# A change to a kernel

A Trainium2 kernel in raw Bass. Each change is traced through the code before it is run; then its result is given, and at the end why.

## The inputs

From the reference program:

~~~python
D_MODEL = 1024
BATCH = 1
SEQ = 1024
DEPTH = 1
DEC_BATCH = 8
DEC_SEQ = 16
PAST_LEN = 256
CHUNK = 64
EPS = 1e-6
NEG_INF = -1e30
N_HEADS_A = 8
N_KV_A = 2
GROUP_A = N_HEADS_A // N_KV_A
HEAD_DIM_A = 64
WINDOW = 128
WIN_CHUNKS = WINDOW // CHUNK
BAND = (WIN_CHUNKS + 1) * CHUNK
N_HEADS_B = 4
DK_B = 128
DV_B = 256
Q_A = N_HEADS_A * HEAD_DIM_A
KV_A = N_KV_A * HEAD_DIM_A
Q_B = N_HEADS_B * DK_B
V_B = N_HEADS_B * DV_B
D_IN = Q_A + 2 * KV_A + 2 * Q_B + 2 * V_B + 2 * D_MODEL
SPLITS = (Q_A,
          Q_A + KV_A,
          Q_A + 2 * KV_A,
          Q_A + 2 * KV_A + Q_B,
          Q_A + 2 * KV_A + 2 * Q_B,
          Q_A + 2 * KV_A + 2 * Q_B + V_B,
          Q_A + 2 * KV_A + 2 * Q_B + 2 * V_B)
N_KEYS = 128
N_EXPERTS = N_KEYS * N_KEYS
PEER_HEADS = 8
PEER_QDIM = 256
PEER_HALF = PEER_QDIM // 2
PEER_TOPK = 16
PEER_BLOCK = 128
kernel_name = 'streaming_swa_retention_peer_step'
_drawn_inputs = setup_inputs
def setup_inputs(seed: int = 0) -> dict:
    key = jax.random.key(seed)
    ks = jax.random.split(key, 20)
    f32 = jnp.float32
    def nrm(k, shape, scale):
        return jax.random.normal(k, shape, f32) * scale
    return {
        'x_prompt': nrm(ks[0], (BATCH, SEQ, D_MODEL), 1.0),
        'x_sample': nrm(ks[1], (DEC_BATCH, DEC_SEQ, D_MODEL), 1.0),
        'cache_swa_k': nrm(ks[2], (DEPTH, DEC_BATCH, WINDOW, N_KV_A, HEAD_DIM_A), 1.0),
        'cache_swa_v': nrm(ks[3], (DEPTH, DEC_BATCH, WINDOW, N_KV_A, HEAD_DIM_A), 1.0),
        'state_ret': nrm(ks[4], (DEPTH, DEC_BATCH, N_HEADS_B, DK_B, DV_B), 0.5),
        'norm_mix': 1.0 + nrm(ks[5], (DEPTH, D_MODEL), 0.01),
        'w_in': nrm(ks[6], (DEPTH, D_MODEL, D_IN), D_MODEL ** -0.5),
        'b_gate': nrm(ks[7], (DEPTH, 2 * D_MODEL), 0.02),
        'attn_sinks': nrm(ks[8], (DEPTH, N_HEADS_A), 0.5),
        'w_branch_a': nrm(ks[9], (DEPTH, Q_A, D_MODEL), Q_A ** -0.5),
        'w_branch_b': nrm(ks[10], (DEPTH, V_B, D_MODEL), V_B ** -0.5),
        'w_out': nrm(ks[11], (DEPTH, D_MODEL, D_MODEL), D_MODEL ** -0.5),
        'norm_ffn': 1.0 + nrm(ks[12], (DEPTH, D_MODEL), 0.01),
        'peer_w_q': nrm(ks[13], (DEPTH, D_MODEL, PEER_HEADS * PEER_QDIM), D_MODEL ** -0.5),
        'peer_sub_k1': nrm(ks[14], (DEPTH, N_KEYS, PEER_HALF), PEER_HALF ** -0.5),
        'peer_sub_k2': nrm(ks[15], (DEPTH, N_KEYS, PEER_HALF), PEER_HALF ** -0.5),
        'peer_u': nrm(ks[16], (DEPTH, N_EXPERTS, D_MODEL), D_MODEL ** -0.5),
        'peer_v': nrm(ks[17], (DEPTH, N_EXPERTS, D_MODEL), PEER_HEADS ** -0.5),
        'norm_final': 1.0 + nrm(ks[18], (D_MODEL,), 0.01),
    }
def setup_inputs(seed=0):
    import zlib
    import numpy as np
    out = dict(_drawn_inputs(seed))
    spreads = {}
    factors = {'norm_mix': 3.317,
     'b_gate': 5.9,
     'attn_sinks': 33.064,
     'norm_ffn': 12.088,
     'norm_final': 33.398}
    for name, (base, spread) in spreads.items():
        noise = np.random.default_rng([zlib.crc32(name.encode()), seed]).standard_normal(out[name].shape)
        drawn = base * np.exp(spread * noise) if base else spread * noise
        out[name] = jnp.asarray(drawn.astype(out[name].dtype))
    for name, factor in factors.items():
        out[name] = (out[name] * factor).astype(out[name].dtype)
    return out
~~~

## The kernel

This version passes the check below. Parts that the changes do not touch are left out, as marked.

~~~python
import math
from contextlib import ExitStack
import concourse.bass as bass
import numpy as np
from concourse import mybir
P = 128
D = 1024
KT = D // P
SEQ, DEC_B, DEC_S = 1024, 8, 16
NB = 1 + SEQ // P
CHUNK, WINDOW, EPS, NEG = 64, 128, 1e-6, -1e30
HA, KV, GRP, HD = 8, 2, 4, 64
HB, DK, DV = 4, 128, 256
QA, KA, VA, QB, KB, VB, RG, GA, GB, D_IN = (0, 512, 640, 768, 1280, 1792, 2816, 3840, 4864, 5888)
WT = 16
WC = D_IN // WT
NKEY, PH, TOPK = 128, 8, 16
# ... lines 18 to 24 stand in the diff
LOG_DECAY = [math.log1p(-(2.0 ** (-5.0 - h))) for h in range(HB)]
f32 = mybir.dt.float32
u32 = mybir.dt.uint32
# ... lines 28 to 30 left out
def shape_tables():
    q = np.arange(P)[:, None].astype(np.float64)
    slopes = 2.0 ** -(np.arange(HA) + 1.0)
# ... lines 34 to 36 left out
    alibi = np.where(seen[:, None, :], -slopes[None, :, None] * dist[:, None, :], NEG)
    row = np.arange(P)
    ks = np.arange(WINDOW + DEC_S)[None, :]
    alibi_s = -slopes[row // DEC_S][:, None] * np.abs(WINDOW + (row % DEC_S)[:, None] - ks)
# ... lines 41 to 70 left out
def trunk_kernel(nc, t, o):
    V, S, G, T = nc.vector, nc.scalar, nc.gpsimd, nc.tensor
    ctx = ExitStack()
    with ctx:
        def sb(stack, name, shape, dt=f32):
            return stack.enter_context(nc.sbuf_tensor(name, shape, dt))
        def sem(name):
            return ctx.enter_context(nc.semaphore(name))
# ... lines 79 to 85 left out
        uv_d = dram("uv_d", (NEXP, 2 * D))
# ... lines 87 to 90 left out
        def bank(b, n=1):
            return ps[:, b:b + n, :].rearrange("p b n -> p (b n)")
# ... lines 93 to 102 left out
        def pool_table(g, lo, hi):
            for part in range(lo, hi):
                if part >= 2:
                    g.wait_ge(s_uv[part % 2], 32 * (part // 2))
                    g.sem_inc(s_pool, 1)
                g.dma_start(uv_d[part * P:(part + 1) * P, 0:D], rows(t["peer_u"], part)).then_inc(s_uv[part % 2], 16)
# ... lines 109 to 121 stand in the diff
                @block.sync
                def _(sp):
                    sp.dma_start(gm[:], t["norm_mix"]).then_inc(s_g, 16)
                    sp.dma_start(xg0[:], t["x_t"][:, 0:2 * P].rearrange("(k p) n -> p k n", p=P)).then_inc(s_xt, 16)
                    for p in range(WT // 2):
# ... lines 127 to 131 left out
                        sp.dma_start(w0[:, p % 2].rearrange("p j k c -> p j (k c)"),
                                     t["w_in"][2 * p * P:(2 * p + 2) * P, :].rearrange("(j p) c -> p j c", p=P)).then_inc(s_w[p % 2], 16)
                    for q in range(4):
                        sp.wait_ge(s_zact, 2 * (WT // 4) * (q + 1))
                        cols = slice(q * (WT // 4) * WC, (q + 1) * (WT // 4) * WC)
# ... lines 137 to 144 left out
                def _(act):
# ... lines 146 to 153 left out
                    for n in range(WT):
                        for b in range(2):
                            m = 2 * n + b
                            act.wait_ge(s_mm, m + 1)
                            S.activation((Z1 if b else Z)[:, n * WC:(n + 1) * WC], ps[:, m % AB, 0:WC], ACT.Copy, scale=rstd[:, b:b + 1]).then_inc(s_zact, 1)
# ... lines 159 to 169 left out
                def _(pe):
                    pe.wait_ge(s_xg, KT)
                    for n in range(WT):
# ... lines 173 to 175 left out
                        for b in range(2):
# ... lines 177 to 179 left out
                            for k in range(KT):
                                mm = T.matmul(ps[:, m % AB, 0:WC], xg0[:, k, b * P:(b + 1) * P], w0[:, p % 2, n % 2, k, :],
                                              start=(k == 0), stop=(k == KT - 1))
                            mm.then_inc(s_mm, 1)
        names = ("z1 z1b zq z2 xld t1 qkv scores sm_s sm_m sm_mx sm_d exp den rden prob pt ptc oat "
                 "oatc st atm ro kvp stn stats var rs rstd yn silu ysil yt ytc ga gates ya yb "
                 "mixb mix mixt mixtc wo x1 ssq2 ms2 sq2 r2 h2 x1st h2st kdec").split()
        s = {n: sem("b_" + n) for n in names}
        s_bw, s_bt, s_cache, s_stl, s_sto = sem("b_weights"), sem("b_tables"), sem("b_cache"), sem("b_state_in"), sem("b_state_out")
        s_copy, s_mask, s_wb, s_fin = sem("b_cache_copy"), sem("b_sample_tables"), sem("b_wb_wo"), sem("b_final_rows")
# ... lines 190 to 192 left out
        def rest_of_table(sp, lo, hi):
            for part in range(lo, hi):
                sp.dma_start(uv_d[part * P:(part + 1) * P, 0:D], rows(t["peer_u"], part)).then_inc(s_uvs, 16)
                sp.dma_start(uv_d[part * P:(part + 1) * P, D:], rows(t["peer_v"], part)).then_inc(s_uvs, 16)
# ... lines 197 to 209 stand in the diff
            HO = sb(b_, "HO_s", [P, D])
            sb(b_, "keys_rest", [P, DEC_B * (WINDOW + DEC_S) - D])
            vc = sb(b_, "vc", [P, DEC_B, P])
            vn = sb(b_, "vn", [DEC_S, DEC_B, P])
            qbd = sb(b_, "qbd", [P, DEC_B, P])
            alibi_s = sb(b_, "alibi_s", [P, WINDOW + DEC_S])
            intra_s = sb(b_, "intra_s", [P, HB, P])
# ... lines 217 to 227 stand in the diff
            def load_mixers(sp, blk, half):
                sp.dma_start(mixers[half], rows(z_d[:, 0:RG], blk)).then_inc(s["z1b" if half else "z1"], 16)
            def wait_mixers(eng, blk, half):
                eng.wait_ge(s["z1b" if half else "z1"], 8 * (blk - half) + 16)
            def load_gates(sp, blk):
                sp.dma_start(gates, rows(z_d[:, RG:], blk)).then_inc(s["z2"], 16)
            def load_rows(sp, blk):
                sp.dma_start(X[:], rows(t["x"], blk)).then_inc(s["xld"], 16)
            def store_rows(sp, blk):
                sp.wait_ge(s["x1"], blk + 1)
                sp.dma_start(rows(x1_d, blk), X[:]).then_inc(s["x1st"], 16)
# ... lines 239 to 267 left out
            def pe_output(pe, blk):
# ... lines 269 to 272 left out
                mm.then_inc(s["wo"], 1)
# ... lines 274 to 286 left out
            def act_sigmoids(act, blk):
                act.wait_ge(s["ga"], blk + 1)
                S.activation(z(GA, 2 * D), z(GA, 2 * D), ACT.Sigmoid).then_inc(s["gates"], 1)
            def act_gated(act, blk):
# ... lines 291 to 293 left out
                S.activation(yT[:].rearrange("p k n -> p (k n)"), bank(6, 2), ACT.Copy).then_inc(s["ytc"], 1)
            def act_mix(act, blk):
                act.wait_ge(s["mixt"], blk + 1)
                S.activation(yT[:].rearrange("p k n -> p (k n)"), bank(4, 2), ACT.Copy).then_inc(s["mixtc"], 1)
            def act_deviation(act, blk):
                act.wait_ge(s["var"], blk + 1)
                S.activation(sdv[:], sdv[:], ACT.Sqrt).then_inc(s["rs"], 1)
            def act_square2(act, blk):
                act.wait_ge(s["x1"], blk + 1)
                S.activation(HO[:], X[:], ACT.Square, accum_out=sm2[:, 0:1]).then_inc(s["ssq2"], 1)
            def act_root2(act, blk):
                act.wait_ge(s["ms2"], blk + 1)
                S.activation(sm2[:, 2:3], sm2[:, 1:2], ACT.Sqrt).then_inc(s["sq2"], 1)
            def dve_softmax(v, blk, width, sinks, step):
                pr = Pr[:, :, 0:width]
                v.wait_ge(s["sm_s"], blk + 1)
                V.tensor_reduce(mx[:], pr, op=ALU.max, axis=AX.X).then_inc(s["sm_m"], 1)
                v.wait_ge(s["sm_m"], blk + 1)
                V.tensor_tensor(mx[:], mx[:], sinks, ALU.max).then_inc(s["sm_mx"], 1)
                v.wait_ge(s["sm_mx"], blk + 1)
                V.tensor_scalar(ngm[:], mx[:], -1.0, None, ALU.mult)
                V.tensor_tensor(es[:], sinks, mx[:], ALU.subtract).then_inc(s["sm_d"], 1)
            def dve_probs(v, blk, width, scaled):
                pr = Pr[:, :, 0:width]
                v.wait_ge(s["exp"], blk + 1)
                V.tensor_tensor(rs[:], rs[:], es[:], ALU.add).then_inc(s["den"], 1)
                v.wait_ge(s["den"], blk + 1)
                V.reciprocal(rs[:], rs[:]).then_inc(s["rden"], 1)
                v.wait_ge(s["rden"], blk + 1)
                if scaled:
                    V.tensor_tensor(pr, pr, rs[:].unsqueeze(2).to_broadcast([P, HA, width]), ALU.mult).then_inc(s["prob"], 1)
            def dve_retention_norm(v, blk, b0, step):
# ... lines 326 to 332 left out
                q.then_inc(s["stats"], 1)
                v.wait_ge(s["stats"], blk + 1)
                V.tensor_scalar(sdv[:], mv[:, :, 1], EPS, None, ALU.add).then_inc(s["var"], 1)
                v.wait_ge(s["rs"], blk + 1)
                V.reciprocal(sdv[:], sdv[:]).then_inc(s["rstd"], 1)
# ... lines 338 to 341 left out
                q.then_inc(s["yn"], 1)
            def dve_gate(v, blk):
                v.wait_ge(s["yn"], blk + 1)
                v.wait_ge(s["silu"], blk + 1)
                V.tensor_tensor(z(RG, D), z(RG, D), yn[:].rearrange("p h n -> p (h n)"), ALU.mult).then_inc(s["ysil"], 1)
            def dve_biases(v, blk):
                v.wait_ge(s["z2"], 16 * blk + 16)
                V.tensor_tensor(z(GA, 2 * D), z(GA, 2 * D), bg[:], ALU.add).then_inc(s["ga"], 1)
            def dve_merge(v, blk):
                v.wait_ge(s["gates"], blk + 1)
# ... lines 352 to 368 left out
            with nc.Block() as block:
# ... lines 370 to 406 left out
                def _(g):
                    g.wait_ge(s_wb, 16)
# ... lines 409 to 411 left out
                def _(pe):
# ... lines 413 to 434 left out
                    pe.wait_ge(s["atm"], 1)
# ... lines 436 to 444 left out
                    for h in range(HB):
                        if h == 1:
                            pe_gated_transposes(pe, 0)
                            pe.wait_ge(s_bw, 16 * 4)
                            pe.wait_ge(s_wb, 16)
# ... lines 450 to 456 left out
                    pe.wait_ge(s_wb, 32)
                    pe_output(pe, 0)
                @block.scalar
                def _(act):
# ... lines 461 to 463 left out
                    S.activation(kcT[:, :, WINDOW:], ps[:, 3, 0:P].rearrange("p (b n) -> p b n", b=DEC_B), ACT.Copy).then_inc(s["qkv"], 1)
                    S.activation(kbT[:].rearrange("p h n -> p (h n)"), bank(2), ACT.Copy).then_inc(s["qkv"], 1)
                    act_exps(act, 0, WINDOW + DEC_S)
                    act.wait_ge(s["pt"], 1)
                    S.activation(PT[:, :, 0, :], bank(0, 2).rearrange("p (b n) -> p b n", b=DEC_B), ACT.Copy).then_inc(s["ptc"], 1)
# ... lines 469 to 475 left out
                def _(v):
                    V.memset(qbd[:], 0.0).then_inc(s_zero, 1)
                    V.memset(qm[:], 0.0).then_inc(s_zero, 1)
# ... lines 479 to 483 left out
                    V.tensor_copy(qbT[:].rearrange("p h n -> p (h n)"), bank(1)).then_inc(s_qbd, 1)
# ... lines 485 to 487 left out
                    V.tensor_tensor(diag, bank(1).rearrange("p (h b n) -> p h b n", h=HB, b=DEC_B),
                                    into_s[:].rearrange("p h (b n) -> p h b n", b=DEC_B), ALU.mult).then_inc(s_qm, 1)
# ... lines 490 to 503 left out
                    V.tensor_copy(PT[0:DEC_S, :, 1, :], ps[0:DEC_S, 2:4, :].rearrange("p c (b n) -> p (c b) n", n=P)).then_inc(s["ptc"], 1)
                    v.wait_ge(s["oat"], 1)
                    V.tensor_copy(oaT[:].rearrange("p j n -> p (j n)"), bank(4)).then_inc(s["oatc"], 1)
                    v.wait_ge(s["st"], 1)
                    V.tensor_tensor(atm[:].rearrange("p h n -> p (h n)"), bank(6), intra_s[:].rearrange("p h n -> p (h n)"), ALU.mult).then_inc(s["atm"], 1)
# ... lines 509 to 518 left out
        def pe_block(pe, blk, half, merge):
# ... lines 520 to 527 left out
            pe_scores_b(pe, blk, 4)
            if merge:
                pe_gated_transposes(pe, blk - 1)
# ... lines 531 to 537 stand in the diff
                mm = T.transpose(ps[:, n // 4, (n % 4) * P:(n % 4 + 1) * P], Pr[:, n // 2, (n % 2) * P:(n % 2 + 1) * P], ident[:])
            mm.then_inc(s["pt"], 1)
            if merge:
                pe_mix_transposes(pe, blk - 1)
            pe.wait_ge(s["ptc"], 2 * blk + 2)
            for kv in range(KV):
                for j in range(GRP):
                    for c in range(2):
                        mm = T.matmul(ps[HD * kv:HD * kv + HD, 0, j * P:(j + 1) * P], va[:, c, HD * kv:HD * kv + HD],
                                      PT[:, GRP * kv + j, c, :], start=(c == 0), stop=(c == 1))
            mm.then_inc(s["oat"], 1)
            for h in range(HB):
                d = ps[:, 2 + h // 2, (h % 2) * DV:(h % 2 + 1) * DV]
                T.matmul(d, atm[:, h, :], z(VB + h * DV, DV, half), start=True, stop=False)
                mm = T.matmul(d, qdT[:, h, :], st[:, h, :], start=False, stop=True)
# ... lines 553 to 560 left out
            pe.wait_ge(s["yn"], blk + 1)
        def act_block(act, blk, half, merge):
            act.wait_ge(s["t1"], blk + 1)
            S.activation(qaT[:].rearrange("p h n -> p (h n)"), bank(0), ACT.Copy)
            S.activation(kbT[:].rearrange("p h n -> p (h n)"), bank(2), ACT.Copy).then_inc(s["qkv"], 1)
# ... lines 566 to 577 left out
            for g in range(2):
                S.activation(PT[:, 4 * g:4 * g + 4].rearrange("p h c n -> p (h c n)"), bank(2 * g, 2), ACT.Copy).then_inc(s["ptc"], 1)
# ... lines 580 to 582 left out
            S.activation(oaT[:].rearrange("p j n -> p (j n)"), bank(0), ACT.Copy).then_inc(s["oatc"], 1)
# ... lines 584 to 587 left out
        def dve_block(v, blk, half, merge):
# ... lines 589 to 614 left out
            V.scalar_tensor_tensor(Pr[:, :, 0:P], sc[:, :, 0:P], HD ** -0.5, alibi_c[:] if blk == 1 else alibi[:, :, 0:P], ALU.mult, ALU.add).then_inc(s["sm_s"], 1)
            v.wait_ge(s["st"], blk + 1)
            V.tensor_tensor(atm[:].rearrange("p h n -> p (h n)"), bank(4), intra[:].rearrange("p h n -> p (h n)"), ALU.mult).then_inc(s["atm"], 1)
# ... lines 618 to 641 left out
        def z(lo, n, half=0):
            if lo < VB:
                return zqk[:, lo:lo + n]
            return zv[:, half, lo - VB:lo - VB + n] if lo < RG else gates[:, lo - RG:lo - RG + n]
        def load_keys_part(sp, blk):
            sp.dma_start(zqk[:], rows(z_d[:, 0:VB], blk)).then_inc(s["zq"], 16)
        def load_values_part(sp, blk):
            sp.dma_start(zv[:, blk % 2], rows(z_d[:, VB:RG], blk)).then_inc(s[HALF[blk % 2]], 16)
# ... lines 650 to 652 left out
        def load_gates(sp, blk):
            sp.dma_start(gates[:], rows(z_d[:, RG:], blk)).then_inc(s["z2"], 16)
        def load_tables(sp):
            sp.dma_start(outd[:], t["out_dec"]).then_inc(s_tab, 16)
            sp.dma_start(into[:].rearrange("p h n -> p (h n)"), t["into"]).then_inc(s_tab, 16)
            sp.dma_start(alibi[:].rearrange("p h n -> p (h n)"), t["alibi"]).then_inc(s_mask, 16)
            sp.dma_start(intra[:].rearrange("p h n -> p (h n)"), t["intra"]).then_inc(s_mask, 16)
            sp.dma_start(sink[:], t["sinks"].to_broadcast([P, HA])).then_inc(s_mask, 16)
# ... lines 661 to 675 stand in the diff
                ("mx", [HA]), ("ngm", [HA]), ("es", [HA]), ("rs", [HA]), ("stats", [HB, 6]), ("mv", [HB, 2]), ("sdv", [HB]))]
        def score_buffers(b_, tag):
            return [sb(b_, n + tag, [P] + shape) for n, shape in (
# ... lines 679 to 686 stand in the diff
            sp.wait_ge(s["ya"], blk + 1)
            for k in range(chunks):
                sp.dma_start(wq[:, k], t["peer_w_q"][k * P:(k + 1) * P, :]).then_inc(s_cw, 16)
# ... lines 690 to 698 stand in the diff
        va = sb(mid, "va", [P, 2, P])
        IXD1 = sb(mid, "IXD1", [P, NK], u32)
        GD1 = sb(mid, "GD1", [P, NK])
# ... lines 702 to 705 left out
        UG = NK // PH
        ORDER = [("u", 0)] + [x for g in range(1, PH) for x in (("u", g), ("v", g - 1))] + [("v", PH - 1)]
        ORDER1 = [("u", 0), ("u", 1), ("v", 0), ("u", 2), ("v", 1), ("v", 2)]
        USES, USES1 = 2 * NK // RING, 2 * AHEAD // RING
        def key_buffers(stack, tag):
            return [sb(stack, n + tag, [P] + shape) for n, shape in (
                ("kt", [2, NKEY]), ("H", [D]), ("hT", [KT, P]), ("SC", [16, NKEY]))]
# ... lines 713 to 749 left out
        def act_keys_second(act, blk):
# ... lines 751 to 756 left out
            S.activation((SC1 if blk else SC)[:].rearrange("p k n -> p (k n)"), bank(4, 4), ACT.Copy).then_inc(c["v1"], 1)
# ... lines 758 to 760 left out
        def act_gelu(act, blk, grp):
            act.wait_ge(d["act"], PH * blk + grp + 1)
# ... lines 763 to 800 left out
        def dve_keys(part, v, blk, step):
# ... lines 802 to 824 left out
            elif part == 5:
                step.did(V.tensor_copy(IF[:], II[:]))
                V.tensor_tensor(CA[:].rearrange("p h (i j) -> p h i j", i=TOPK),
                                VV[:, 0::2, :].unsqueeze(3).to_broadcast([P, PH, TOPK, TOPK]),
                                VV[:, 1::2, :].unsqueeze(2).to_broadcast([P, PH, TOPK, TOPK]), ALU.add).then_inc(c["cand"], 1)
# ... lines 830 to 835 left out
            elif part == 10:
                dve_places(BP, BV, CA, 8, PH).then_inc(c["b2"], 1)
            elif part == 11:
                v.wait_ge(d["gtc"], blk + 1)
                V.tensor_tensor(GT[:], BV[:], BV[:, :, 0:1].to_broadcast([P, PH, TOPK]), ALU.subtract).then_inc(c["gd"], 1)
# ... lines 841 to 852 left out
            elif part == 18:
                V.scalar_tensor_tensor(I12[:, 0, :], I12[:, 0, :], float(NKEY), I12[:, 1, :], ALU.mult, ALU.add).then_inc(c["idxf"], 1)
                v.wait_ge(c["idxf"], blk + 1)
                V.tensor_copy(IX[:], I12[:, 0, :]).then_inc(c["idx"], 1)
            elif part == 19:
                v.wait_ge(c["ge"], blk + 1)
                V.tensor_reduce(GS[:], GT[:], op=ALU.add, axis=AX.X).then_inc(c["gsum"], 1)
# ... lines 860 to 862 left out
                V.tensor_tensor(GT[:], GT[:], GS[:].unsqueeze(2).to_broadcast([P, PH, TOPK]), ALU.mult).then_inc(c["gate"], 1)
# ... lines 864 to 872 left out
        def dve_experts(v, blk, more):
# ... lines 874 to 877 left out
            for n in range(2 * NK):
# ... lines 879 to 884 left out
                if kind == "v" and n % UG == 0:
                    cols = slice(grp * UG, (grp + 1) * UG)
                    v.wait_ge(d["gelu"], PH * blk + grp + 1)
                    V.tensor_tensor(WG[:, cols], GE[:, cols], GD[:, cols], ALU.mult).then_inc(d["wgt"], 1)
                    v.wait_ge(d["wgt"], PH * blk + grp + 1)
# ... lines 890 to 894 left out
                row = ring[:, n % RING, :]
# ... lines 896 to 902 left out
                elif k < 2:
                    V.tensor_scalar(ACC[:, k], row, WG[:, k:k + 1], None, ALU.mult).then_inc(d["freed"], 1)
                else:
                    v.wait_ge(d["freed"], 2 * NK * blk + RING + n - 1)
                    V.scalar_tensor_tensor(ACC[:, k % 2], row, WG[:, k:k + 1], ACC[:, k % 2], ALU.mult, ALU.add).then_inc(d["freed"], 1)
# ... lines 908 to 911 left out
            V.tensor_tensor(ACC[:, 0], ACC[:, 0], X1[:], ALU.add).then_inc(d["y"], 1)
# ... lines 913 to 915 left out
        def dve_out(v, blk):
# ... lines 917 to 919 left out
            V.scalar_tensor_tensor(X1[:], ACC[:, 0], m4[:, 3:4], nf[:], ALU.mult, ALU.mult).then_inc(d["yo"], 1)
        def dve_experts_ahead(v):
# ... lines 922 to 924 left out
            for n in range(2 * AHEAD):
# ... lines 926 to 931 left out
                if kind == "v" and n % UG == 0:
                    cols = slice(grp * UG, (grp + 1) * UG)
                    v.wait_ge(d["gelu"], PH + grp + 1)
                    V.tensor_tensor(WG[:, cols], GE[:, cols], GD1[:, cols], ALU.mult).then_inc(d["wgt"], 1)
                    v.wait_ge(d["wgt"], PH + grp + 1)
                row = ring[:, n % RING, :]
                v.wait_ge(s_ring[n % RING], USES * 16 + 16 * (n // RING + 1))
                if kind == "u":
                    V.tensor_tensor_reduce(out=row, in0=row, in1=H2A, scale=1.0, scalar=0.0, op0=ALU.mult,
# ... lines 941 to 944 left out
                elif k == 0:
                    V.tensor_scalar(ACCA, row, WG[:, k:k + 1], None, ALU.mult).then_inc(d["freed"], 1)
                else:
                    v.wait_ge(d["freed"], base + n)
                    V.scalar_tensor_tensor(ACCA, row, WG[:, k:k + 1], ACCA, ALU.mult, ALU.add).then_inc(d["freed"], 1)
        early = ctx.enter_context(ExitStack())
        kt, H, hT, SC = key_buffers(early, "_s")
        q_ = ctx.enter_context(ExitStack())
# ... lines 953 to 959 stand in the diff
            stats = rows64[:, spare + 4 * HA:spare + 4 * HA + 6 * HB].rearrange("p (h n) -> p h n", h=HB)
# ... lines 961 to 967 stand in the diff
                pass
            with nc.Block() as block:
                @block.sync
                def _(sp):
# ... lines 972 to 974 left out
                    load_gates(sp, 1)
                    load_gains(sp)
# ... lines 977 to 996 stand in the diff
                    pe_keys_rows(pe, 0)
                    pe_output(pe, 1)
# ... lines 999 to 1023 left out
                    dve_merge(v, 1)
                    dve_residual(v, 1)
                    dve_norm2(v, 1)
# ... lines 1027 to 1033 stand in the diff
            IXD = sb(m, "IXD_s", [P, NK], u32)
            GD = sb(m, "GD_s", [P, NK])
            ring = rows64[:].rearrange("p (r n) -> p r n", r=RING)
# ... lines 1037 to 1043 stand in the diff
            GATES_AT, GATES1_AT, GELUS1_AT, NORM_AT, GAIN_AT = 4, 56, (89, 96, 102), 86, 3
            def gelu_at(n):
                return (n - 9) // 10 if 9 <= n < 9 + 10 * PH and (n - 9) % 10 == 0 else None
            with nc.Block() as block:
                @block.sync
                def _(sp):
                    sp.dma_start(H[:], rows(h2_d, 1)).then_inc(c["hld"], 16)
                    sp.dma_start(io[:], t["iota16"]).then_inc(s_cw, 16)
                    for k in range(KT):
                        sp.dma_start(xg[:, k, :], t["x_t"][k * P:(k + 1) * P, 2 * P:]).then_inc(s_xt, 16)
# ... lines 1054 to 1058 left out
                    sp.dma_start(X1[:], rows(x1_d, 0)).then_inc(d["x1"], 16)
                    for tile in range(2, WT):
# ... lines 1061 to 1063 left out
                        sp.wait_ge(s_mm, 2 * WT + PB * (tile - 1))
# ... lines 1065 to 1067 left out
                    sp.dma_start(rows(o["y"], 0), X1[:]).then_inc(d["yst"], 16)
# ... lines 1069 to 1088 left out
                def _(act):
# ... lines 1090 to 1093 left out
                    for n in range(WT * PB):
# ... lines 1095 to 1110 left out
                        S.activation(zo[:, tile % 2, b, :], ps[:, n % AB, 0:WC], ACT.Copy, scale=rstd[:, b + 2:b + 3]).then_inc(s_zact, 1)
                        if b == PB - 1:
                            act.wait_ge(s_zact, 2 * WT + AB + n + 1)
                            act.dma_start(z_t[:, :, tile * WC:(tile + 1) * WC], zo[:, tile % 2]).then_inc(s_zst[tile % 2], 16)
# ... lines 1115 to 1117 left out
                def _(v):
# ... lines 1119 to 1124 left out
                    for part in range(PARTS):
                        if part == GAIN_AT:
                            v.wait_ge(s_xt, 16 + 16 * KT)
                            for k in range(KT):
                                V.tensor_scalar(xg[:, k, :], xg[:, k, :], gm[:, k:k + 1], None, ALU.mult).then_inc(s_xg, 1)
# ... lines 1130 to 1149 left out
        PG, PTS = 3, 4
# ... lines 1151 to 1154 left out
        RS = 8
        GK = 2
        GR, DR = 8, 4
# ... lines 1158 to 1183 left out
        def dve_search(part, v, blk, step):
# ... lines 1185 to 1209 left out
            elif part == 10:
                step.did(V.tensor_copy(IF[:], II[:]))
                V.tensor_tensor(CA[:].rearrange("p h (i j) -> p h i j", i=TOPK),
                                VV[:, 0::2, :].unsqueeze(3).to_broadcast([P, PH, TOPK, TOPK]),
                                VV[:, 1::2, :].unsqueeze(2).to_broadcast([P, PH, TOPK, TOPK]), ALU.add).then_inc(c["cand"], 1)
# ... lines 1215 to 1220 left out
            elif part == 15:
                dve_places(BP, BV, CA, 8, PH).then_inc(c["b2"], 1)
            elif part == 16:
                V.tensor_tensor(GT[:], BV[:], BV[:, :, 0:1].to_broadcast([P, PH, TOPK]), ALU.subtract).then_inc(c["gd"], 1)
# ... lines 1225 to 1236 left out
            elif part == 23:
                V.scalar_tensor_tensor(I12[:, 0, :], I12[:, 0, :], float(NKEY), I12[:, 1, :], ALU.mult, ALU.add).then_inc(c["idxf"], 1)
                v.wait_ge(c["idxf"], blk + 1)
                V.tensor_copy(IX[:], I12[:, 0, :]).then_inc(c["idx"], 1)
            elif part == 24:
                v.wait_ge(c["ge"], blk + 1)
                V.tensor_reduce(GS[:], GT[:], op=ALU.add, axis=AX.X).then_inc(c["gsum"], 1)
# ... lines 1244 to 1246 left out
                V.tensor_tensor(GT[:], GT[:], GS[:].unsqueeze(2).to_broadcast([P, PH, TOPK]), ALU.mult).then_inc(c["gate"], 1)
# ... lines 1248 to 1253 left out
            v.wait_ge(e["h3"], BEFORE["h3"] + 16 * blk)
            V.tensor_copy(H2[:], H3[:]).then_inc(e["hcp"], 1)
        def dve_hand_gates(v, blk):
# ... lines 1257 to 1263 stand in the diff
            rv = sb(b_, "rv", [P, PG, D])
            AC1 = sb(b_, "AC1", [P, D])
            H21 = sb(b_, "H21", [P, D])
            DOT1, GE1, WG1 = [sb(b_, n, [P, w]) for n, w in (("DOT1", REST), ("GE1", REST), ("WG1", SET))]
# ... lines 1268 to 1274 stand in the diff
            nf1 = sb(b_, "nf_n", [P, D])
            sb(b_, "score_rest", [P, 2 * P])
            with ExitStack() as dotted:
# ... lines 1278 to 1281 left out
            H = zv[:, 1]
            Q = zv[:].rearrange("p j (k n) -> p (j k) n", n=P)
            CA = zv[:].rearrange("p j (h n) -> p (j h) n", n=TOPK * TOPK)
            SC = Pr[:].rearrange("p h (c n) -> p (h c) n", c=2)
            qT = bg[:].rearrange("p (k n) -> p k n", n=P)
            chunks = [wqc[:, 0], wqc[:, 1], Pr[:].rearrange("p h n -> p (h n)")]
# ... lines 1288 to 1292 left out
            def dve_expert_dots(v, grp):
                if grp == 0:
                    v.wait_ge(s_h2, 48)
                for k in places(grp):
                    row = ru[:, k % PG, :]
# ... lines 1298 to 1300 left out
            def dve_expert_values(v, grp):
# ... lines 1302 to 1306 left out
                for k in places(grp):
                    row = rv[:, k % PG, :]
# ... lines 1309 to 1313 left out
                    V.scalar_tensor_tensor(AC1[:], row, WG1[:, k % SET:k % SET + 1], AC1[:], ALU.mult, ALU.add).then_inc(d["accz"], 1)
# ... lines 1315 to 1389 left out
            with nc.Block() as block:
                @block.sync
                def _(sp):
# ... lines 1393 to 1409 left out
                    for blk in range(2, NB):
# ... lines 1411 to 1428 left out
                        if blk > 2:
# ... lines 1430 to 1436 left out
                            sp.dma_start(rows(x1_d, blk - 1), X[:]).then_inc(s["x1st"], 16)
# ... lines 1438 to 1442 left out
                    sp.dma_start(o["sp"].rearrange("(h p) v -> p h v", p=DK), st[:]).then_inc(s_sto, 16)
# ... lines 1444 to 1452 left out
                    sp.dma_start(rows(x1_d, NB - 1), X[:]).then_inc(s["x1st"], 16)
# ... lines 1454 to 1549 left out
        with ExitStack() as m:
            kt, H, hT, SC = key_buffers(m, "_p")
            CA, DOT, GE, WG, nf, m4 = search_buffers(m, "_p")
# ... lines 1553 to 1559 stand in the diff
            H3 = sb(m, "H3", [P, D])
            gdi = sb(m, "gdi", [P, GR, P])
            dg = sb(m, "dg", [P, DR, P])
# ... lines 1563 to 1595 left out
            def pe_values(pe, blk, later):
                for k in range(NK):
                    if k == 0:
# ... lines 1599 to 1605 stand in the diff
                        if blk is FB and k == KEYS_Q:
                            pe.wait_ge(s_cw, CW + 16 * KT)
                        pe_keys_step(pe, later, k)
# ... lines 1609 to 1627 left out
            def act_diagonals(act, blk, g):
# ... lines 1629 to 1631 left out
                for k in range(g * GK, (g + 1) * GK):
                    if k % GK == 0:
                        act.wait_ge(e["gdi"], BEFORE["gdi"] + NK * (blk - 1) + (g + 1) * GK)
                        act.wait_ge(e["gelu"], BEFORE["gelu"] + NK // GK * (blk - 1) + g + 1)
                        act.wait_ge(e["free"], BEFORE["free"] + NK * (blk - 1) + k + GK - DR)
                    S.activation(dg[:, k % DR, :], gdi[:, k % GR, :], ACT.Copy, scale=GE[:, k:k + 1]).then_inc(e["diag"], 1)
# ... lines 1638 to 1665 left out
            def dve_sum(v, blk):
                v.wait_ge(e["free"], BEFORE["free"] + NK * blk)
                v.wait_ge(e["x1"], BEFORE["x1"] + 16 * blk)
                V.tensor_tensor(ACC[:], X1[:], bank(6, 2), ALU.add).then_inc(e["y"], 1)
# ... lines 1670 to 1672 left out
            def dve_out(v, blk):
# ... lines 1674 to 1676 left out
                V.scalar_tensor_tensor(X1[:], ACC[:], m4[:, 3:4], nf[:], ALU.mult, ALU.mult).then_inc(e["yo"], 1)
            def dve_values(v, blk, before, more):
                if more is not None:
# ... lines 1680 to 1686 stand in the diff
                    if before is not None:
                        if k == 1:
# ... lines 1689 to 1705 left out
            with nc.Block() as block:
                @block.sync
                def _(sp):
# ... lines 1709 to 1711 left out
                    sp.dma_start(X1[:], rows(x1_d, FB)).then_inc(e["x1"], 16)
# ... lines 1713 to 1719 left out
                    def turn_over(blk):
                        sp.wait_ge(e["yo"], BEFORE["yo"] + blk)
                        sp.dma_start(rows(o["y"], blk), X1[:]).then_inc(e["yst"], 16)
                        sp.wait_ge(e["yst"], BEFORE["yst"] + 16 * blk)
                        sp.dma_start(X1[:], rows(x1_d, blk + 1)).then_inc(e["x1"], 16)
# ... lines 1725 to 1734 left out
                    sp.dma_start(rows(o["y"], NB - 1), X1[:]).then_inc(e["yst"], 16)
# ... lines 1736 to 1764 left out
                def _(g):
                    for i in range(2):
                        g.wait_ge(s_uv[i], 32 * (TABLE_S // 2))
                        g.sem_inc(d["pool"], 1)
                    g.wait_ge(s_uvs, 32 * (NEXP // P - TABLE_S))
                    g.sem_inc(d["pool"], 1)
                    with g.Fori(FB, NB) as blk:
                        g.wait_ge(e["ixd"], BEFORE["ixd"] + blk)
                        g.sem_inc(d["pool"], 1)
                        for n in range(NK):
                            if n % GK == 0:
                                g.wait_ge(e["free"], BEFORE["free"] + NK * (blk - 1) + n + GK - RS)
                                g.sem_inc(d["pool"], 1)
# ... lines 1778 to 1784 stand in the diff
    from concourse.bass_utils import run_bass_kernel_spmd
    i = {n: np.asarray(a) for n, a in inputs.items()}
    x = np.concatenate([i["x_sample"].reshape(P, D), i["x_prompt"].reshape(SEQ, D)], 0)
    pair = [h for j in range(GRP) for h in (j, GRP + j)]
    w_in = i["w_in"][0]
    w_in = np.concatenate([w_in[:, :HA * HD].reshape(D, HA, HD)[:, pair].reshape(D, HA * HD), w_in[:, HA * HD:]], 1)
    sinks = i["attn_sinks"][0]
    a = {
        "x": x, "x_t": x.T,
        "w_in": w_in.reshape(KT, P, WT, WC).transpose(2, 1, 0, 3).reshape(WT * P, KT * WC),
        "norm_mix": i["norm_mix"][0].reshape(KT, P).T,
        "b_gate": i["b_gate"], "norm_ffn": i["norm_ffn"], "norm_final": i["norm_final"].reshape(1, D),
        "sinks": sinks.reshape(1, HA), "sinks_rows": np.repeat(sinks, DEC_S).reshape(P, 1),
        "cache_kt": i["cache_swa_k"].reshape(DEC_B * WINDOW, P).T,
        "cache_k": i["cache_swa_k"].reshape(DEC_B * WINDOW, P), "cache_v": i["cache_swa_v"].reshape(DEC_B * WINDOW, P),
        "state": i["state_ret"].reshape(DEC_B * HB * DK, DV),
# ... lines 1801 to 1820 left out
~~~

## The check

Each version is built for the chip and then run in the instruction-level simulator with its race detector on. The run must end, and the outputs must be finite and agree with the reference within bounds. A version can fail by a data race, a semaphore race, a deadlock, NaN or inf, wrong values, a read of memory that it has not written, or a refusal by the build. The simulator fills memory that was never written with NaN and refuses most reads of bytes that still belong to an earlier tile.

## Change 1, to the kernel above

~~~diff
--- before.py
+++ after.py
@@ -18,7 +18,7 @@
 NEXP = NKEY * NKEY
 NK = PH * TOPK
 EARLY = 1
-TABLE_A, TABLE_BS, TABLE_E, TABLE_S, TABLE_P = 24, 46, 62, 88, 108
+TABLE_A, TABLE_BS, TABLE_E, TABLE_S, TABLE_P = 24, 46, 77, 84, 108
 AHEAD = 48
 RING = 16
 LOW = -3.0e38
@@ -109,13 +109,19 @@
                 g.dma_start(uv_d[part * P:(part + 1) * P, D:], rows(t["peer_v"], part)).then_inc(s_uv[part % 2], 16)
         rstd = sb(ctx, "rstd", [P, NB])
         gm = sb(ctx, "gm", [P, KT])
+        rows64 = sb(ctx, "rows64", [P, KT * PH * 256])
+        rows32 = sb(ctx, "rows32", [P, KT * D])
+        wq = rows64[:].rearrange("p (k n) -> p k n", k=KT)
+        wo = rows32[:].rearrange("p (k n) -> p k n", k=KT)
+        FREE = 12 * D
+        wa, wb = rows64[:, 0:4 * D].rearrange("p (k n) -> p k n", k=4), rows64[:, 4 * D:FREE].rearrange("p (k n) -> p k n", k=KT)
         first = ctx.enter_context(ExitStack())
         Z = sb(first, "Z0", [P, D_IN])
         with ExitStack() as a:
             xg0 = sb(a, "xg0", [P, KT, 2 * P])
             Z1 = sb(a, "Z1", [P, D_IN])
             xn = sb(a, "xn", [P, NB, D])
-            w0 = sb(a, "w0", [P, 2, 2, KT, WC])
+            w0 = rows64[:, 0:4 * KT * WC].rearrange("p (i j k c) -> p i j k c", i=2, j=2, k=KT)
             ssq = sb(a, "ssq", [P, NB])
             junk = sb(a, "junk", [P, 2, D])
             with nc.Block() as block:
@@ -197,13 +203,13 @@
         def block_buffers(b_, tag):
             return [sb(b_, n + tag, [P] + shape) for n, shape in (
                 ("X", [D]),
-                ("Pr", [HA, 2 * P]),
-                ("PT", [HA, 2, P]),
                 ("qbT", [HB, P]), ("kbT", [HB, P]), ("atm", [HB, P]), ("oaT", [GRP, P]), ("yn", [HB, DV]), ("yT", [KT, P]),
-                ("bg", [2 * D]), ("gf", [D]), ("wa", [4, D]), ("sink", [HA]), ("mx", [HA]), ("ngm", [HA]), ("es", [HA]),
+                ("bg", [2 * D]), ("gf", [D]), ("sink", [HA]), ("mx", [HA]), ("ngm", [HA]), ("es", [HA]),
                 ("rs", [HA]), ("stats", [HB, 6]), ("mv", [HB, 2]), ("sdv", [HB]), ("sm2", [4]))]
         with first as b_:
-            X, Pr, PT, qbT, kbT, atm, oaT, yn, yT, bg, gf, wa, sink, mx, ngm, es, rs, stats, mv, sdv, sm2 = block_buffers(b_, "_s")
+            Pr = rows64[:, FREE:FREE + 2 * D].rearrange("p (h n) -> p h n", h=HA)
+            PT = rows64[:, FREE + 2 * D:].rearrange("p (h c n) -> p h c n", h=HA, c=2)
+            X, qbT, kbT, atm, oaT, yn, yT, bg, gf, sink, mx, ngm, es, rs, stats, mv, sdv, sm2 = block_buffers(b_, "_s")
             sink_s = sb(b_, "sink_col", [P, 1])
             with ExitStack() as keys:
                 kcT = sb(keys, "kcT", [P, DEC_B, WINDOW + DEC_S])
@@ -217,11 +223,8 @@
             into_s = sb(b_, "into_s", [P, HB, P])
             out_s = sb(b_, "out_s", [P, DEC_B, HB])
             st_s = sb(b_, "st_s", [P, HB, DEC_B, DV])
-            wb = sb(b_, "wb_s", [P, KT, D])
-            with ExitStack() as masked:
-                qm = sb(masked, "qm", [P, HB, DEC_B, P])
-                kdm = sb(masked, "kdm", [P, DEC_B, HB, DK])
-            wo = sb(b_, "wo_s", [P, KT, D])
+            qm = rows32[:, 0:4 * D].rearrange("p (h b n) -> p h b n", h=HB, b=DEC_B)
+            kdm = rows32[:, 4 * D:].rearrange("p (b h d) -> p b h d", b=DEC_B, h=HB)
             mixers, gates = [Z[:, 0:RG]], Z[:, RG:]
             def z(lo, n, half=0):
                 return mixers[half][:, lo:lo + n] if lo < RG else gates[:, lo - RG:lo - RG + n]
@@ -531,7 +534,7 @@
             pe.wait_ge(s["atm"], blk + 1)
             if merge:
                 if blk == 3:
-                    pe.wait_ge(s_wb, 16 * 7)
+                    pe.wait_ge(s_wb, 16 * 4)
                 pe_branches(pe, blk - 1)
             pe.wait_ge(s["prob"], blk + 1)
             for n in range(2 * HA):
@@ -661,15 +664,11 @@
         def load_gains(sp):
             sp.dma_start(bg[:], t["b_gate"].to_broadcast([P, 2 * D])).then_inc(s_bw, 16)
             sp.dma_start(gf[:], t["norm_ffn"].to_broadcast([P, D])).then_inc(s_bw, 16)
-        def load_branches(sp):
-            sp.dma_start(wa[:], t["w_branch_a"].rearrange("(k p) n -> p k n", p=P)).then_inc(s_wb, 16)
-            sp.dma_start(wb[:], t["w_branch_b"].rearrange("(k p) n -> p k n", p=P)).then_inc(s_wb, 16)
-            sp.dma_start(wo[:], t["w_out"].rearrange("(k p) n -> p k n", p=P)).then_inc(s_wb, 16)
         def prompt_buffers(b_, tag):
             return [sb(b_, n + tag, [P] + shape) for n, shape in (
                 ("zv", [2, RG - VB]), ("gates", [D_IN - RG]), ("X", [D]), ("Pr", [HA, 2 * P]),
                 ("atm", [HB, P]), ("oaT", [GRP, P]), ("yn", [HB, DV]), ("yT", [KT, P]),
-                ("bg", [2 * D]), ("gf", [D]), ("wo", [KT, D]),
+                ("bg", [2 * D]), ("gf", [D]),
                 ("qdT", [HB, P]), ("outd", [HB]), ("kdec", [HB, DK]), ("sink", [HA]), ("sm2", [4]))]
         def moment_buffers(b_, tag):
             return [sb(b_, n + tag, [P] + shape) for n, shape in (
@@ -679,8 +678,7 @@
                 ("intra", [HB, P]), ("into", [HB, P]),
                 ("qaT", [GRP, P]), ("qbT", [HB, P]), ("kbT", [HB, P]))]
         def shared_rows():
-            return (rows64[:, 0:4 * D].rearrange("p (k n) -> p k n", k=4), rows64[:, 4 * D:FREE].rearrange("p (k n) -> p k n", k=KT),
-                    rows64[:, FREE:FREE + VB], rows64[:, FREE + VB:FREE + VB + HA * 2 * P].rearrange("p (h n) -> p h n", h=HA))
+            return (rows64[:, FREE:FREE + VB], rows64[:, FREE + VB:FREE + VB + HA * 2 * P].rearrange("p (h n) -> p h n", h=HA))
         def over(Pr, yT):
             return Pr[:].rearrange("p h (c n) -> p h c n", c=2), yT[:].rearrange("p k n -> p (k n)")
         def load_queries(sp, blk, chunks):
@@ -690,9 +688,6 @@
         IXDP = sb(ctx, "IXD_p", [P, NK], u32)
         GDP = sb(ctx, "GD_p", [P, NK])
         io = sb(ctx, "io", [P, TOPK])
-        rows64 = sb(ctx, "rows64", [P, KT * PH * 256])
-        wq = rows64[:].rearrange("p (k n) -> p k n", k=KT)
-        FREE = 12 * D
         mid = ctx.enter_context(ExitStack())
         st = sb(mid, "st", [P, HB, DV])
         kaT = sb(mid, "kaT", [P, 2, P])
@@ -953,7 +948,7 @@
         Q = sb(q_, "Q_s", [P, 16, P])
         qT = sb(q_, "qT_s", [P, 16, P])
         with ExitStack() as b_:
-            (zv, gates, X, Pr, atm, oaT, yn, yT, bg, gf, wo, qdT,
+            (zv, gates, X, Pr, atm, oaT, yn, yT, bg, gf, qdT,
              outd, kdec, sink, sm2) = prompt_buffers(b_, "_e")
             spare = FREE + VB + HA * 2 * P
             mx, ngm, es, rs = [rows64[:, spare + HA * i:spare + HA * (i + 1)] for i in range(4)]
@@ -961,7 +956,7 @@
             mv = rows64[:, spare + 64:spare + 64 + 2 * HB].rearrange("p (h n) -> p h n", h=HB)
             sdv = rows64[:, spare + 96:spare + 96 + HB]
             intra, into, qaT, qbT, kbT = score_buffers(b_, "_e")
-            wa, wb, zqk, alibi = shared_rows()
+            zqk, alibi = shared_rows()
             alibi_c = zv[:, 0].rearrange("p (h n) -> p h n", h=HA)
             PT, HO = over(Pr, yT)
             def dve_point(v, blk, j):
@@ -977,20 +972,18 @@
                     load_rows(sp, 1)
                     sp.dma_start(H[:], rows(h2_d, 0)).then_inc(c["hld"], 16)
                     load_keys_tables(sp)
-                    load_branches(sp)
                     load_queries(sp, 1, KT)
                     store_rows(sp, 1)
                     sp.wait_ge(s["x1st"], 16 * 2)
                     sp.wait_ge(s["h2st"], 16 * 2)
                 @block.gpsimd
                 def _(g):
-                    g.wait_ge(s_wb, 16 * 5)
+                    g.wait_ge(s["xld"], 16 * 2)
                     g.sem_inc(s_pool, 1)
                     pool_table(g, TABLE_BS, TABLE_E)
                 @block.tensor
                 def _(pe):
                     pe_block(pe, 1, 1, False)
-                    pe.wait_ge(s_wb, 16 * 5)
                     pe_gated_transposes(pe, 1)
                     pe_branches(pe, 1)
                     pe_mix_transposes(pe, 1)
@@ -1027,7 +1020,7 @@
         q_.close()
         with ExitStack() as m:
             ACC = sb(m, "ACC_s", [P, 2, D])
-            X1 = sb(m, "X1_s", [P, D])
+            X1 = rows32[:, KT * (NB - 2) * P:]
             H2 = sb(m, "H2_s", [P, D])
             CA, DOT, GE, WG, nf, m4 = search_buffers(m, "_s")
             VV, II, IF, BV, BP, AU, AF, I12, IX, GT, GS = list_buffers(m, "_s")
@@ -1037,7 +1030,7 @@
             SC1 = sb(m, "SC1_s", [P, 16, NKEY])
             H2A, ACCA = [SC1[:, 8 * i:8 * i + 8, :].rearrange("p k n -> p (k n)") for i in range(2)]
             PB = NB - 2
-            xg = sb(m, "xg", [P, KT, PB * P])
+            xg = rows32[:, 0:KT * PB * P].rearrange("p (k n) -> p k n", k=KT)
             w = sb(m, "w", [P, 2, KT, WC])
             zo = sb(m, "zo", [P, 2, PB, WC])
             z_t = z_d[2 * P:, :].rearrange("(b p) c -> p b c", p=P)
@@ -1257,7 +1250,7 @@
             v.wait_ge(c["gate"], blk + 1)
             V.tensor_copy(GD[:], GT[:].rearrange("p h k -> p (h k)")).then_inc(e["gtc"], 1)
         with ExitStack() as b_:
-            (zv, gates, X, Pr, atm, oaT, yn, yT, bg, gf, wo, qdT,
+            (zv, gates, X, Pr, atm, oaT, yn, yT, bg, gf, qdT,
              outd, kdec, sink, sm2) = prompt_buffers(b_, "_p")
             mx, ngm, es, rs, stats, mv, sdv = moment_buffers(b_, "_p")
             PT, HO = over(Pr, yT)
@@ -1268,7 +1261,7 @@
             m41 = sb(b_, "m41", [P, 4])
             with ExitStack() as scored:
                 intra, into, qaT, qbT, kbT = score_buffers(scored, "_p")
-            wa, wb, zqk, alibi = shared_rows()
+            zqk, alibi = shared_rows()
             hT = sb(b_, "hT_n", [P, KT, P])
             wqc = rows64[:, FREE:].rearrange("p (j n) -> p j n", j=2)
             kt = sb(b_, "kt_n", [P, 2, NKEY])
@@ -1553,7 +1546,8 @@
             VV, II, IF, BV, BP, AU, AF, I12, IX, GT, GS = list_buffers(m, "_p")
             Q = sb(m, "Q", [P, 16, P])
             qT = sb(m, "qT", [P, 16, P])
-            ring = sb(m, "ring", [P, RS, 2 * D])
+            own = sb(m, "ring", [P, RS // 2, 2 * D])
+            ring = [rows32[:, 2 * D * i:2 * D * (i + 1)] for i in range(RS // 2)] + [own[:, i] for i in range(RS // 2)]
             ACC = sb(m, "ACC", [P, D])
             X1 = sb(m, "X1", [P, D])
             H2 = sb(m, "H2", [P, D])
@@ -1599,7 +1593,7 @@
                         pe.wait_ge(e["y"], BEFORE["y"] + blk - 1)
                     pe.wait_ge(e["diag"], BEFORE["diag"] + NK * (blk - 1) + k + 1)
                     for n in range(2):
-                        mm = T.matmul(bank(6 + n), dg[:, k % DR, :], ring[:, k % RS, D + n * 512:D + (n + 1) * 512],
+                        mm = T.matmul(bank(6 + n), dg[:, k % DR, :], ring[k % RS][:, D + n * 512:D + (n + 1) * 512],
                                       start=(k == 0), stop=(k == NK - 1))
                     mm.then_inc(e["free"], 1)
                     if later is not None:
@@ -1680,7 +1674,7 @@
                     step = Steps(v, s_vstep, BEFORE["step"] + DVE_P * (more - 1))
                 v.wait_ge(e["hcp"], BEFORE["hcp"] + blk)
                 for k in range(NK):
-                    row = ring[:, k % RS, 0:D]
+                    row = ring[k % RS][:, 0:D]
                     v.wait_ge(s_ring[k % RS], BEFORE["ring"] + 16 * (NK // RS) * (blk - 1) + 16 * (k // RS + 1))
                     V.tensor_tensor_reduce(out=row, in0=row, in1=H2[:], scale=1.0, scalar=0.0, op0=ALU.mult,
                                            op1=ALU.add, accum_out=DOT[:, k:k + 1]).then_inc(e["dot"], 1)
@@ -1778,7 +1772,7 @@
                             if n == NK - UG:
                                 g.wait_ge(e["ixl"], BEFORE["ixl"] + blk)
                                 g.sem_inc(d["pool"], 1)
-                            g.indirect_dma_start(ring[:, n % RS, :], None, uv_d,
+                            g.indirect_dma_start(ring[n % RS], None, uv_d,
                                                  bass.IndirectOffsetOnAxis(ap=IXD[:, n:n + 1], axis=0)).then_inc(s_ring[n % RS], 16)
 def kernel(**inputs):
     import concourse.bacc as bacc
~~~

### Trace

1. The hunks in order.
- Constants: `TABLE_E` 62 to 77, `TABLE_S` 88 to 84.
- Over them lie `wq`, `wo`, `wa`, `wb`; `w0` becomes `rows64[:, 0:11776]`.
- Sample phase: `Pr` and `PT` become the tail of `rows64`; `wa` leaves `block_buffers`.
- Sample phase: `wb_s` and `wo_s` disappear; `qm` and `kdm` become the halves of `rows32`.
- `pe_block`: the `s_wb` wait at blk 3 goes from 7 to 4 units of 16.
- `load_branches` is removed, `wo` leaves `prompt_buffers`, and `shared_rows` returns two views.
- Early block: `load_branches(sp)` and the PE wait go; the gpsimd wait moves from `s_wb` to `s["xld"]`.
- Search block: `X1` and `xg` become parts of `rows32`.
- Last phase: `ring` becomes a list of eight APs, four in `rows32` and four in `own`.

2. Table parts. `pool_table` waits `s_uv[part % 2]` for `32 * (part // 2)`. At part 2 that is 32 on semaphore 0, which part 0 fills with two DMAs. At part 76, the last of the early block, it is 32*38 on semaphore 0; parts 0, 2, ..., 74 are 38 parts. At part 77 semaphore 1 must reach 32*38, and odd parts 1 to 75 are 38. An odd `TABLE_E` therefore breaks nothing in the parity. The last block waits `32 * (TABLE_S // 2)` = 32*42 on each semaphore, and parts 0 to 83 give 42 each. The other queue owes `32 * (NEXP // P - TABLE_S)` = 32*44, two DMAs of 16 for each part from 84 to 127. The hidden calls of `pool_table` and `rest_of_table` are not printed; the final counts fit their named bounds.

3. Shapes of the views. `w0`: 2*2*8*368 = 11776, below 16384. `wa` is 4*1024 and `wb` 8*1024, ending at `FREE` = 12288. `Pr` is 8*256 = 2048, and `PT` is 8*2*128 = 2048 from 14336 to 16384. `qm` is 4*8*128 = 4096 and `kdm` 8*4*128 = 4096. `xg` is 8*7*128 = 7168, and `X1` takes the remaining 1024. Four ring slots of 2048 fill 8192. All rearrangements split one contiguous free dimension, so partitions still come from dim 0, as the Trainium skill's SBUF page requires.

4. Space, in bytes. The sample phase is near the limit.
- Rows: 65536 + 32768 = 98304. `Z0`: 23552.
- `block_buffers`: 8192 floats of wide buffers plus 80 small ones (mx, ngm, es, rs 32; sink 8; stats 24; mv 8; sdv 4; sm2 4), 33088 bytes; `sink_col` 4.
- Keys or `HO_s` plus `keys_rest`: 4608. `vc`, `vn`, `qbd`: 12288. `alibi_s` 576. `intra_s` and `into_s` 4096. `out_s` 128. `st_s` 32768.
- Sum: 98304 + 23552 + 33088 + 4 + 4608 + 12288 + 576 + 4096 + 128 + 32768 = 209412, against about 212992 usable.
The old phase had `Pr`, `PT`, `wa`, `wb` and one 8192-float area shared by `wo` and `qm`/`kdm`: 2048+2048+4096+8192+8192 = 24576 floats, exactly `rows64` plus `rows32`. The total, with any hidden `ctx` buffers, is unchanged.

5. Space elsewhere. Phase A is 98304 + 23552 + `xg0` 8192 + `Z1` 23552 + `xn` 36864 + `junk` 8192 + `ssq` 36 = 198692, which leaves about 14 KB. The early and prompt phases exchange an 8192-float `wo` for `rows32`. The search phase exchanges `X1` + `xg` = 8192 floats for it. The last phase exchanges half of the 16384-float ring. Each stays equal.

6. Phase A to sample. Could a weight load hit `w0` while PE still reads it? `w0` is read in phase A's Block, and the load into `wa` was into a buffer allocated after that Block, so it is issued in the next one. `w0` ends at 11776, below `Pr`. The phase is closed by the Block's end.

7. `wo` over `qm` and `kdm`. Is this a new overlap? Formerly the `masked` stack was closed before `wo_s` was allocated, so `wo_s` took the same 8192 floats. The old load already had to follow the reads of both masks. The guard is in left-out lines, but the aliasing is unchanged. The PE then uses `pe.wait_ge(s_wb, 32)` before `pe_output(pe, 0)`.

8. Are the weights intact for block 1 without `load_branches`? In the sample phase PE waits `s_bw` at 64 and `s_wb` at 16 and 32, so `wa`, `wb` and `wo` have landed; Blocks carry that forward. Early writes to `rows64`: `zqk` at 12288 to 14080, `alibi` to 16128, statistics from 16128 to 16228. All lie above `FREE`, and the sample's `Pr` and `PT`, which they cover, are dead. `load_queries` overwrites the entire `rows64`, but begins with `sp.wait_ge(s["ya"], blk + 1)`, the guard that already protected the same `wa` and `wb` addresses. `pe_output(pe, 1)` follows `pe_keys_rows` and reads `rows32`, which the queries do not touch. The removed PE wait is therefore not needed.

9. `s_wb` counts. Sample gives 2 units, and formerly early gave 3, hence the old 5. The blk 3 wait was 7, so two later loads count. Now 2 + 2 = 4, as written. Does a `wo` reload count too? A third unit in the same batch would have made the old 7 meetable by the wrong DMAs, so the `wo` reload probably counts elsewhere. It is required, since `xg` and `X1` now lie over it; the old `wo_p` was a distinct tensor and also needed its own load. That line is not printed, and `wo[:]` still works on an AP.

10. `g.wait_ge(s["xld"], 16 * 2)`. `load_rows` gives 16 for each block: block 0 in the sample phase and `load_rows(sp, 1)` here make 32. That load is before SP's `ya` wait and depends on nothing from gpsimd. No third `xld` increment is printed in the Block. The wait is reachable and unambiguous. The table copies it releases write DRAM only.

11. Search phase on `rows32`. The `xg` loads by SP and the `X1` load start after the early Block, where the last `wo` read was. They are disjoint, 0 to 7168 and 7168 to 8192. `xg` is scaled after `s_xt` is complete and is read by PE; the z stores leave from `zo`. The y store reads `X1`, and the next phase writes `wo` over those bytes. Is that store complete? The lines after `sp.dma_start(rows(o["y"], 0), X1[:])` are left out. Previously `X1_s` was also freed and reused, so a completion wait is expected, but this is the least provable place.

12. Last phase. `rows32` held `wo`, last read for block 8 in the preceding Block. Gathers start in the new Block. Slot k%8 below 4 is `rows32`, else `own`. `row = ring[k % RS][:, 0:D]` and the matmul `[:, D + n * 512:...]` select the same halves as before. The gather writes the 2048-wide AP `ring[n % RS]`, gated by `e["free"]` for n + 2 - 8, so slot 0 at n = 8 waits for at least value 2 in the block's base. This is unchanged. All three printed users were converted.

13. Address shifts. Other buffers move because `wo` left the middle of `prompt_buffers`. The overlay of `score_buffers`, 2560 floats, by `hT_n` 1024 + `kt_n` 256 + `nf_n` 1024 + `score_rest` 256 still matches. A DMA not awaited at a Block end could now meet another buffer, but the printed ends do wait (`x1st` and `h2st` at 32).

14. Weighing. No printed line fails. The riskiest new access is PE's block 1 read of the resident `wa`, `wb` and `wo`. It is closed by the sample's `s_wb` 32 wait and by the `ya` wait in `load_queries`. The remaining doubt is the hidden end of the y store from `X1` before the `wo` reload. The forecast is a pass.

Verdict before the run: it passes the check (chance of passing: 84 in 100).

### Result

The version failed with a data race.

~~~text
RaceCondition: Single-core race (core 0)
WRITE(CA_s) without proper synchronization with prior op READ(qT_s) which is PE instruction #715, but this WRITE is only synchronized with PE instructions through #650.
Prior Instruction I-1751 :  PE Matmult out=[dt.float32@ps_set+3072:[[4096, 128], [1, 128]]] in=[dt.float32@kt_s_set:[[256, 128], [1, 128]], dt.float32@qT_s_set+1024:[[2048, 128], [1, 128]]] start_tensor_calc=True stop_tensor_calc=True tile_size=(128, 128) tile_position=(0, 0) 
Current Instruction I-3210 : DVE TensorTensor out=[dt.float32@CA_s_set:[[2048, 128], [1, 2048]]] in=[dt.float32@VV_s_set:[[256, 128], [32, 8], [1, 16], [0, 16]], dt.float32@VV_s_set+16:[[256, 128], [32, 8], [0, 16], [1, 16]]] op=AluOpType.add  update:S[c_cand]++1
~~~

## Trying a fix

The message names a DVE write of `CA_s` that is ordered only after PE #650, while PE #715 reads `qT_s+1024`. `q_.close()` frees `Q_s` and `qT_s`, 2048 floats each. Formerly `ACC_s` 2048, `X1_s` 1024 and `H2_s` 1024 covered exactly those 4096. Change 1 moves `X1` to `rows32`, so `CA_s` starts at 3072, on `qT_s` float 1024. Block 0's candidates need all its scores, so #715 is likely block 1's ninth score, still computed through `qT_s` in the search phase. A repair can keep early-written lists off `qT_s`. A filler would cost 4096 bytes in a nearly full phase. `SC1_s` has exactly 2048 floats, and its printed copy reads all four score banks, so it likely follows the last read of `qT_s`. No other printed place shows this slip.

~~~diff
--- before.py
+++ after.py
@@ -1022,4 +1022,5 @@
             ACC = sb(m, "ACC_s", [P, 2, D])
             X1 = rows32[:, KT * (NB - 2) * P:]
+            SC1 = sb(m, "SC1_s", [P, 16, NKEY])
             H2 = sb(m, "H2_s", [P, D])
             CA, DOT, GE, WG, nf, m4 = search_buffers(m, "_s")
@@ -1028,5 +1029,4 @@
             GD = sb(m, "GD_s", [P, NK])
             ring = rows64[:].rearrange("p (r n) -> p r n", r=RING)
-            SC1 = sb(m, "SC1_s", [P, 16, NKEY])
             H2A, ACCA = [SC1[:, 8 * i:8 * i + 8, :].rearrange("p k n -> p (k n)") for i in range(2)]
             PB = NB - 2
~~~

`ACC_s` again covers `Q_s`, `SC1_s` covers `qT_s` exactly, and `H2_s` and `CA_s` start beyond both. The total is unchanged and no count moves. `SC1_s` takes block 1's scores only after the PE has produced them from `qT_s`; its halves `H2A` and `ACCA` come into use later. The remaining risks are a hidden early use of `SC1_s`, and a second fault behind this one, such as the reload of `wo` over `X1` in `rows32`. A pass is more likely than not. Chance of passing: 80 in 100.

The patched version passed the check.

The run confirms that moving `SC1_s` over `qT_s` removes the race, within the simulator, as the patched version was not run on a chip. It cures the fault and gives up no part of the change. That `SC1_s` is written after the last read of `qT_s`, that `H2A` and `ACCA` come later, that #715 belongs to block 1 and that the search phase is nearly full rest on left-out lines. No other printed place is shown to need mending.

## Why change 1 failed

The deciding rule comes from the code's stack allocation and the message: a reused address needs its last reader ordered before the new write.

Before the change, the buffers over `qT_s` were `X1_s` and `H2_s`, and `CA_s` began just past it. `CA_s` therefore needed no wait between the matmuls that read `qT_s` and its write; the placement was the protection. The change also dropped `H2_s` onto the first half of `qT_s`, which the message does not name.

In the patched version `SC1_s` covers 2048 to 4096, `H2_s` 4096 to 5120, and `CA_s` starts at 5120, so both are clear of `qT_s`.

On a chip DVE could overwrite queries before PE reads them: the Trainium skill's architecture overview calls unsynchronized access to one memory a real hazard (not run).

The trace in hindsight. Step 13 went wrong. It saw that "Other buffers move", but looked only at `prompt_buffers` and the `score_buffers` overlay, then closed on "A DMA not awaited at a Block end", as if only DMAs could outlive a phase. Step 5 compared totals for the search phase and never laid out addresses; an equal total hides that `X1_s` vanished from between `ACC` and `H2`.

The risk was visible: `m` loads `H` for block 1, `SC1` receives block 1's scores, and `qT` is bound to `qT_s` with no printed rebinding in `m`.

Step 11 looked only inside `rows32`. Step 14 ranked PE's block 1 read of the resident weights as the riskiest access and left the y store as the remaining doubt, so neither pointed at `CA_s`. The patched version leaves both alone and passes. Its "No printed line fails" is false: the printed new `X1` line is what moves `CA_s` onto `qT_s`. Recounted, the byte sums of steps 4 and 5 and the table counts of step 2 hold.

To carry over. When a buffer is removed, added, resized or moved in a stack that reuses a closed one, recompute the start of every buffer that shifts and match each against the closed stack's tensors and their last readers. An overlap is safe where those readers, and the old tensor's last writers, are ordered before the first write. An equal space total says nothing about this.
